# A change to a kernel

A Trainium2 kernel in raw Bass for eight cores. Each change is traced through the code before it is run; then its result is given, and at the end why.

## The inputs

From the reference program:

~~~python
D_MODEL = 1024
BATCH = 1
SEQ = 512
DEPTH = 1
MEM_LEN = 256
EPS = 1e-6
M_HEADS = 4
M_INNER = 2 * D_MODEL
M_HD = M_INNER // M_HEADS
M_CONV = 4
M_CHUNK = 128
A_HEADS = 8
A_QK = D_MODEL // 16
A_V = 2 * A_QK
A_WIDTH = A_HEADS * A_V
Q_BLOCK = 128
X_HEADS = 4
X_HD = D_MODEL // X_HEADS
X_WIDTH = X_HEADS * X_HD
REL_BUCKETS = 32
REL_MAX_DIST = 128
D_FF = 2816
N_BRANCH = 3
IN_SIZES = [M_INNER, M_INNER, M_HEADS, M_HEADS,
            A_HEADS * 2 * A_QK, A_HEADS * 2 * A_QK, A_WIDTH,
            X_WIDTH, N_BRANCH * D_MODEL]
IN_WIDTH = sum(IN_SIZES)
IN_SPLITS = [int(s) for s in np.cumsum(IN_SIZES)[:-1]]
kernel_name = 'hybrid_mlstm_diffattn_xattn_block'
~~~

The reference program's inputs, by name, type and shape, before any split over the cores:

~~~text
x: float32 [1, 512, 1024]
mem: float32 [1, 256, 1024]
positions: int32 [512]
rel_bias: float32 [32, 8]
ffn1_norm: float32 [1, 1024]
ffn1_w_gu: float32 [1, 1024, 5632]
ffn1_w_down: float32 [1, 2816, 1024]
mix_norm: float32 [1, 1024]
mem_norm: float32 [1, 1024]
w_in: float32 [1, 1024, 11272]
b_if: float32 [1, 8]
b_gate: float32 [1, 3072]
m_conv_w: float32 [1, 4, 2048]
m_conv_b: float32 [1, 2048]
m_wq: float32 [1, 4, 512, 512]
m_wk: float32 [1, 4, 512, 512]
m_wv: float32 [1, 4, 512, 512]
m_head_norm: float32 [1, 2048]
a_lam_q1: float32 [1, 64]
a_lam_k1: float32 [1, 64]
a_lam_q2: float32 [1, 64]
a_lam_k2: float32 [1, 64]
a_head_norm: float32 [1, 1024]
w_mem_kv: float32 [1, 1024, 2048]
w_branch_m: float32 [1, 2048, 1024]
w_branch_a: float32 [1, 1024, 1024]
w_branch_x: float32 [1, 1024, 1024]
w_out: float32 [1, 1024, 1024]
ffn2_norm: float32 [1, 1024]
ffn2_w_gu: float32 [1, 1024, 5632]
ffn2_w_down: float32 [1, 2816, 1024]
final_norm: float32 [1024]
~~~

## The kernel

This version passes the check below. Parts that the changes do not touch are left out, as marked.

~~~python
from contextlib import ExitStack
import numpy as np
import concourse.bass as bass
from concourse import mybir
F32 = mybir.dt.float32
F32R = mybir.dt.float32r
BF16 = mybir.dt.bfloat16
I32 = mybir.dt.int32
ALU = mybir.AluOpType
ACT = mybir.ActivationFunctionType
AX = mybir.AxisListType
CORES = 8
P = 128
S = 512
Q = S // CORES
OWN = slice(S - Q, S)
D = 1024
KD = D // P
NT = S // P
F = 2816
KF = F // P
COLS = 256
EPS = 1e-6
KB = 1024
MEM = 256
MT = MEM // P
M_HEADS = 4
M_INNER = 2 * D
M_HD = M_INNER // M_HEADS
MK = M_HD // P
XM = M_HEADS * MK
A_HEADS = 8
A_QK = 64
X_HEADS = 4
X_HD = D // X_HEADS
BUCKETS = 32
LAM_INIT = 0.2
M_SCALE = M_HD ** -0.5
A_SCALE = A_QK ** -0.5
X_SCALE = X_HD ** -0.5
HIDE = -1e30
KEYS4 = S // 4
QSTEP = 16
BSTEPS = Q // QSTEP
HALF = D // 2
C_XM, C_O, C_IF = 0, M_INNER, 2 * M_INNER
C_QA = C_IF + 2 * M_HEADS
C_KA, C_VA, C_QX, C_G = C_QA + D, C_QA + 2 * D, C_QA + 3 * D, C_QA + 4 * D
F_ROW = 32
GU = F // COLS
PARTS = ((0, 4), (4, 8), (8, GU))
LAST = len(PARTS) - 1
MEM_UNITS = (5, 6, 8, 9)
X_PARTS = ((0, 1), (1, 2), (2, 4), (4, 6), (6, 8))
AHEAD = 2
QA_HEAD = 2
GATE = {0: 0, 1: 1, 3: 2}
HI_SLOTS, HI_LATER = 3, 2
ROOT = {name: i + 1 for i, name in enumerate(("ffn1", "mem", "mix", "ffn2", "final"))}
def fill_blocks(h):
    if h + 1 < M_HEADS:
        return ("xm", 2 * (h + 1)), ("xm", 2 * (h + 1) + 1)
    return (("ka", 0), ("ka", 1)) if h + 1 == M_HEADS else (("ka", 2), ("ka", 3))
def next_fill(h):
    return fill_blocks(h + 1)[0] if h + 1 < M_HEADS else ("ka", 2)
def fill_shape(name):
    return name, f"w_{name[0]}", name[1], KD, COLS, True
def side_blocks(h):
    if h == QA_HEAD:
        return [(("qa", c), "w_qa", c, 2, D, False) for c in range(4)]
    return [(("g", GATE[h], c), "w_g", 4 * GATE[h] + c, 2, D, False) for c in range(4)]
def weight_blocks():
    order = []
    def split(name, tensor, index, kts=KD, cols=COLS):
        order.append((name, tensor, index, kts, cols, True))
    def plain(name, tensor, index, kts, cols):
        order.append((name, tensor, index, kts, cols, False))
# ... lines 78 to 92 left out
    for h in range(M_HEADS):
        if h:
            plain(("wv", h - 1), "wv", h - 1, MK, M_HD)
        f0, f1 = fill_blocks(h)
        order.append(fill_shape(f0))
        plain(("wq", h), "wq", h, MK, M_HD)
        for c in range(2):
            plain(("o", h, c), "w_o", 2 * h + c, 4, M_HD)
        plain(("wk", h), "wk", h, MK, M_HD)
        if h == 0:
            for c in range(4):
                plain(("xv", c), "w_xv", c, 4, 2 * X_HD)
        order.extend(side_blocks(h))
        order.append(fill_shape(f1))
    plain(("wv", M_HEADS - 1), "wv", M_HEADS - 1, MK, M_HD)
    for name in fill_blocks(M_HEADS):
        order.append(fill_shape(name))
    def values(half):
        for c in (2 * half, 2 * half + 1):
            plain(("va", c), "w_va", c, KD, COLS)
    def branch(name, lo, hi):
        for c in range(lo, hi):
            plain((name, c), f"w_{name}", c, 2, D)
# ... lines 116 to 130 left out
BLOCKS = weight_blocks()
NUMBER = {b[0]: n for n, b in enumerate(BLOCKS)}
SPLIT = [n for n, b in enumerate(BLOCKS) if b[5]]
SPLIT_NO = {n: i for i, n in enumerate(SPLIT)}
HALVED = [b[0] for b in BLOCKS if b[0][0] in ("down1", "xm", "ka")]
HALF_NO = {name: i for i, name in enumerate(HALVED)}
def hi_slots():
    held = [-1] * HI_SLOTS
    out = []
    for i, n in enumerate(SPLIT):
        later = i - SPLIT_NO[NUMBER[("if", 0)]] - 1
        slot = (later % HI_SLOTS) if later < 0 else later % HI_LATER
        out.append((slot, held[slot]))
        held[slot] = n
    return out
HI = hi_slots()
SLOTS = ([(144 + 8 * i, None) for i in range(4)] + [(136, ("up1", 3)), (192, ("if", 0))]
# ... lines 148 to 151 left out
def ring():
    held = [-1 if gate is None else NUMBER[gate] for _, gate in SLOTS]
    loads = [0] * len(SLOTS)
    out = []
    for n in range(len(BLOCKS)):
        slot = min((s for s in range(len(SLOTS)) if held[s] < n), key=lambda s: held[s])
        loads[slot] += 1 if n else 0
        out.append((slot, loads[slot], held[slot]))
        held[slot] = n
    return out
RING = ring()
TURNS = ["qx"] + [f"x{_h}" for _h in range(X_HEADS)]
# ... lines 164 to 166 left out
TURN = {n: i for i, n in enumerate(TURNS)}
ROWS = [n for n in TURNS if n[0] != "y" or n == "yx"]
ROW = {n: i for i, n in enumerate(ROWS)}
PAR = {}
# ... lines 171 to 175 left out
PAR_COLS = _col
C_IDENT, C_FOLD, C_MASK = 0, P, 2 * P
CONST_COLS = 2 * P + Q
def build(nc, t):
    with ExitStack() as ctx:
        build_in(nc, t, ctx)
def build_in(nc, t, ctx):
    def sem(name):
        return ctx.enter_context(nc.semaphore(name))
    base = -(-nc.sbuf_base // 64) * 64
    def at(name, kb, shape, dtype=F32):
        return nc.alloc_sbuf_tensor_at(name, shape, dtype, offset=base + int(kb * KB))
# ... lines 188 to 204 left out
    smalls = at("smalls", 116.5, [P, 64])
    eps_c = at("eps_c", 116.75, [P, 1])
    tokc = at("tokc", 116.8125, [P, NT, M_HEADS])
    lam4 = at("lam4", 118.625, [A_QK, 4])
# ... lines 209 to 253 left out
    xc = [at(f"xc{i}", (56.0625, 72.125)[i], [P, MK, S]) for i in range(2)]
    xm_tok = at("xm_tok", 80.125, [P, NT, M_HD])
    tok = [at(f"tok{i}", 96 + 2 * i, [P, HALF]) for i in range(2)]
    q_f = at("q_f", 100, [P, MK, Q])
# ... lines 258 to 286 left out
    ident_r = at("ident_r", 207, [P, P], F32R)
    fold = cst[:, C_FOLD:C_FOLD + P]
    stack = cst[:, C_FOLD:C_FOLD + Q]
    mask = cst[:, C_MASK:C_MASK + Q]
    bias_dram = nc.dram_tensor("bias_dram", [A_HEADS * 4, Q, KEYS4], F32, kind="Internal").ap()
    pair = [ctx.enter_context(nc.psum_tensor(f"pair{i}", [P, 2, S], F32)) for i in range(4)]
    def bank(b):
        return pair[b // 2][:, b % 2, :]
    def turned(b, tiles=MK):
        return bank(b)[:, 0:tiles * Q].rearrange("p (k q) -> p k q", q=Q)
    def pcol(name, k=0, n=1):
        return par[:, PAR[name][0] + k:PAR[name][0] + k + n]
    def half_rows(half):
        return slice(half * Q, (half + 1) * Q)
    def quarter(n):
        return slice(n * COLS, (n + 1) * COLS)
# ... lines 303 to 310 left out
    chain_d, chain_a = sem("chain_d"), sem("chain_a")
# ... lines 312 to 330 left out
    tok_made, y_tok_made, tok_turned, fm_made = sem("tok_made"), sem("y_tok_made"), sem("tok_turned"), sem("fm_made")
# ... lines 332 to 335 left out
    pv_ready, den_made = sem("pv_ready"), sem("den_made")
    y_sq_made, y_folded, rms_made = sem("y_sq_made"), sem("y_folded"), sem("rms_made")
    zeros_made, ka_made, xt2_summed, xt2_made = sem("zeros_made"), sem("ka_made"), sem("xt2_summed"), sem("xt2_made")
    a_scored, a_shifted, a_exp, a_mixed = sem("a_scored"), sem("a_shifted"), sem("a_exp"), sem("a_mixed")
# ... lines 340 to 352 left out
    def done(engine, name):
        engine.wait_ge(block_done, NUMBER[name] + 1)
    def tile_done(engine, name, j):
        if j == 0:
            engine.wait_ge(half_done, HALF_NO[name] + 1)
        else:
            done(engine, name)
# ... lines 360 to 383 left out
    def _(pool):
        pool.dma_start(pos_i[:, :], t["pos"]).then_inc(pos_loaded, 16)
        pool.dma_start(rb[:, :], t["rb"]).then_inc(pos_loaded, 16)
        pool.memset(ones[:, :], 1.0).then_inc(consts_made, 1)
        pool.memset(eps_c[:, :], EPS).then_inc(consts_made, 1)
        pool.memset(lamc[0:A_QK, :], 1.0).then_inc(consts_made, 1)
        pool.wait_ge(x_ready, KD)
# ... lines 391 to 421 left out
    def _(act):
        a = nc.scalar
        chain = [0]
        def link(ins):
            chain[0] += 1
            ins.then_inc(chain_a, 1)
            act.wait_ge(chain_a, chain[0])
        def hi(n):
            kts, cols = BLOCKS[n][3:5]
            slot, loads, _ = RING[n]
            i = SPLIT_NO[n]
            act.wait_ge(raw_loaded[slot], 16 * loads)
            hi_slot, before = HI[i]
            if before >= 0:
                act.wait_ge(block_done, before + 1)
            a.activation(w_hi[hi_slot][:, 0:kts * cols], w_raw[slot][:, 0:kts * cols], ACT.Copy)\
                .then_inc(hi_made, 1)
        def ahead(name):
            hi(SPLIT[SPLIT_NO[NUMBER[name]] + AHEAD])
        def hi_of(name):
            hi(NUMBER[name])
        def ln_table():
            link(a.activation(smalls[:, 49:50], eps_c[:, 0:1], ACT.Ln))
        def rsqrt_mean(count, out, ln, src, n):
            ln_table()
            act.wait_ge(norm_summed, count)
            link(a.activation(ln, src, ACT.Ln, bias=eps_c[:, 0:1], scale=1.0 / n))
            a.activation(out, ln, ACT.Exp, scale=-0.5).then_inc(root_made, 1)
        act.wait_ge(consts_made, 3)
        a.activation(smalls[:, 48:49], eps_c[:, 0:1], ACT.Square)
        act.wait_ge(gains_loaded, 16)
        def x_hi(k):
            for g, (k0, k1) in enumerate(X_PARTS):
                if k == k0:
                    act.wait_ge(x_loaded[g], 16)
            a.activation(h_hl[:, 0, k, :], xT[:, k, :], ACT.Copy, scale=pcol("ffn1_norm", k)).then_inc(x_hi_made, 1)
        for k in range(0, KD, 2):
            x_hi(k)
# ... lines 460 to 470 left out
        def bias_step(i):
            act.wait_ge(bias_summed, i + 1)
            if i:
                act.wait_ge(bias_stored, 64 * i)
            a.activation(bias_out[:, :], bank(7), ACT.Identity, bias=rb_base).then_inc(bias_made, 1)
        def mem_rows(n):
            act.wait_ge(mem_turned, n + 1)
            a.activation(mem_tok[:, n // 2, n % 2 * HALF:(n % 2 + 1) * HALF], bank(6), ACT.Copy).then_inc(mem_tok_made, 1)
        def gate_act(i):
            act.wait_ge(gate_scaled, i + 1)
            a.activation(gate_s[:, :, :], gate_s[:, :, :], ACT.Silu).then_inc(gate_made, 1)
        ahead(("gate1", 0))
        gate_act(0)
        for p, (lo, hi_) in enumerate(PARTS):
# ... lines 485 to 504 left out
            for m in range(KD):
                if m % 2 == 0:
                    ahead(("down1", p, m // 2))
                if p == LAST:
                    act.wait_ge(x_added, p * KD + m + 1)
                    a.activation(h_hl[:, 0, m, :], xT[:, m, :], ACT.Copy, scale=pcol("mix_norm", m)).then_inc(h_hi_made, 1)
                    if m >= 3:
                        act.wait_ge(mix_sq_added, m - 2)
# ... lines 513 to 518 left out
        def rows(name, src):
            i = ROW[name]
            if i >= 2:
                act.wait_ge(tok_turned, TURN[ROWS[i - 2]] + 1)
            a.activation(tok[i % 2][:, 0:src.shape[1]], src, ACT.Copy).then_inc(tok_made, 1)
        def tap3(x):
            h, e = divmod(x, MK)
            act.wait_ge(xm_made, x + 1)
            a.activation(xc[h % 2][:, e, :], xm_f[h % 2][:, e, 3:3 + S], ACT.Identity, bias=pcol("m_conv_b", x),
                         scale=pcol("m_conv_w", 16 * 3 + x)).then_inc(tap_made, 1)
        def silu(x):
            h, e = divmod(x, MK)
            act.wait_ge(conv_made, x + 1)
            a.activation(xc[h % 2][:, e, :], xc[h % 2][:, e, :], ACT.Silu).then_inc(silu_made, 1)
        def token_major(h, st):
            act.wait_ge(xt_turned, NT * h + st + 1)
            a.activation(xm_tok[:, st, :], bank(2), ACT.Copy).then_inc(xt_made, 1)
# ... lines 536 to 538 left out
        act.wait_ge(g_scaled, 1)
        a.activation(g_i[:, :], g_t[0:M_HEADS, :], ACT.Identity, bias=bif[:, 0:1])
        link(a.activation(g_f[:, :], g_t[F_ROW:F_ROW + M_HEADS, :], ACT.Copy))
        link(a.activation(g_f[:, :], g_f[:, :], ACT.Identity, bias=bif[:, 1:2]))
        link(a.activation(g_a[:, :], g_f[:, :], ACT.Abs))
        link(a.activation(g_a[:, :], g_a[:, :], ACT.Exp, scale=-1.0))
        a.activation(g_a[:, :], g_a[:, :], ACT.Ln, bias=ones[0:M_HEADS, 0:1]).then_inc(g_pre, 1)
        tap3(0)
        tap3(1)
        done(act, ("qx", 3))
        rows("qx", bank(3))
        tap3(2)
        act.wait_ge(g_rows_made, 1)
        a.activation(g_own[:, 1:3, :], g_own[:, 1:3, :], ACT.Exp).then_inc(g_em_made, 1)
        tap3(3)
        hi_of(("xm", 2))
        for h in range(2):
            done(act, ("xk", h))
            rows(f"x{h}", bank(3 - h % 2))
        silu(0)
        silu(1)
        for h in range(2, X_HEADS):
            done(act, ("xk", h))
            rows(f"x{h}", bank(3 - h % 2))
        act.wait_ge(w_arg, 1)
        a.activation(wT[:, :, :, :], wT[:, :, :, :], ACT.Exp).then_inc(w_made, 1)
        silu(2)
        silu(3)
        def x_exps():
            act.wait_ge(x_max, 1)
            for p in range(2):
                ins = a.activation(p_x[:, p, :], bank(3)[:, p * MEM:(p + 1) * MEM], ACT.Exp,
                                   bias=smalls[:, 18 + p:19 + p], scale=X_SCALE, accum_out=smalls[:, 20 + p:21 + p])
            ins.then_inc(x_exp, 1)
        def x_turns():
            act.wait_ge(x_turned, 1)
            a.activation(x_T[:, :, :, :].rearrange("p a b c -> p (a b c)"), bank(3), ACT.Copy).then_inc(x_T_made, 1)
        def pm_copy(n):
            act.wait_ge(pm_summed, n + 1)
            a.activation(pm[n // 2][:, n % 2 * 2:n % 2 * 2 + 2, :],
                         bank(2 + n % 2).rearrange("p (k c) -> p k c", k=2), ACT.Copy).then_inc(pm_made, 1)
        def head_sq(h):
            done(act, ("wv", h))
            act.wait_ge(den_made, h + 1)
            a.activation(junk[:, :], bank(3)[:, 0:COLS], ACT.Square, scale=smalls[:, 36:37],
                         accum_out=smalls[:, 40:41]).then_inc(y_sq_made, 1)
        def head_rms(h):
            act.wait_ge(y_folded, h + 1)
            link(a.activation(smalls[:, 41:42], bank(7)[:, 386:387], ACT.Ln, bias=eps_c[:, 0:1], scale=1.0 / M_HD))
            a.activation(smalls[:, 42:43], smalls[:, 41:42], ACT.Exp, scale=-0.5).then_inc(rms_made, 1)
        for h in range(M_HEADS):
            f0, f1 = fill_blocks(h)
            more = h + 1 < M_HEADS
            x0 = MK * (h + 1)
            def after_tile(f, j):
                if more:
                    tap3(x0 + 2 * f + j)
            if h:
                act.wait_ge(pv_ready, h)
                rows(f"p{h - 1}", bank(6)[:, COLS:])
            after_tile(0, 0)
            if h:
                head_sq(h - 1)
            if more:
                silu(x0)
            after_tile(0, 1)
            if h:
                head_rms(h - 1)
            else:
                x_exps()
            done(act, ("wq", h))
            rows(f"q{h}", bank(5)[:, 0:COLS])
            if more:
                silu(x0 + 1)
            done(act, ("o", h, 1))
            if h:
                act.wait_ge(y_tok_made, h)
            a.activation(o_f[:, :], bank(4)[:, 0:COLS], ACT.Sigmoid).then_inc(o_made, 1)
            if h == 0:
                x_turns()
                for n in range(4):
                    pm_copy(n)
            token_major(h, 0)
            done(act, ("wk", h))
            rows(f"k{h}", bank(5)[:, 0:COLS])
            token_major(h, 1)
            if h == 0:
                done(act, ("xv", 3))
                rows("yx", bank(3))
            hi_of(f1)
            token_major(h, 2)
            if h == QA_HEAD:
                done(act, ("qa", 3))
                rows("qa", bank(4))
            else:
                act.wait_ge(g_added, GATE[h] + 1)
                a.activation(g_sig[:, GATE[h], :], g_sig[:, GATE[h], :], ACT.Sigmoid).then_inc(g_sig_made, 1)
            hi_of(next_fill(h))
            after_tile(1, 0)
            token_major(h, 3)
            act.wait_ge(scored, h + 1)
            a.activation(s_row[:, :], bank(6)[:, 0:COLS], ACT.Copy).then_inc(s_row_made, 1)
            if more:
                silu(x0 + 2)
            after_tile(1, 1)
            if more:
                silu(x0 + 3)
        def exps(e):
            act.wait_ge(a_shifted, e + 1)
            a.activation(probs[e % 2][:, :], probs[e % 2][:, :], ACT.Exp, bias=smalls[:, 8 + e % 2:9 + e % 2],
                         scale=A_SCALE, accum_out=smalls[:, 10 + e % 2:11 + e % 2]).then_inc(a_exp, 1)
        def x_tok_copy(i):
            act.wait_ge(xt2_summed, i + 1)
            st, c = divmod(i, 2)
            a.activation(x_tok[:, st, c * HALF:(c + 1) * HALF], bank(2 - i % 2 * 2), ACT.Copy,
                         scale=r_tok[:, st:st + 1]).then_inc(xt2_made, 1)
        def xa_copy(n):
            act.wait_ge(xa_summed, n + 1)
            half, p = divmod(n, 4)
            a.activation(xa[half][:, 2 * p:2 * p + 2, :, :],
                         bank(1 - n % 2).rearrange("p (k h q) -> p k h q", k=2, q=Q), ACT.Copy).then_inc(xa_made, 1)
        def a_rms(half):
            done(act, ("va", 2 * half + 1))
            sq2, ln2 = smalls[:, 24 + 2 * half:26 + 2 * half], smalls[:, 56 + 2 * half:58 + 2 * half]
            for j in range(2):
                ins = a.activation(junk[:, j * P:(j + 1) * P], bank(4 + half)[:, j * P:(j + 1) * P], ACT.Square,
                                   accum_out=sq2[:, j:j + 1])
                if j:
                    link(ins)
            link(a.activation(ln2, sq2, ACT.Ln, bias=eps_c[:, 0:1], scale=1.0 / P))
            a.activation(smalls[:, 28 + 2 * half:30 + 2 * half], ln2, ACT.Exp, scale=-0.5).then_inc(a_r_made, 1)
        act.wait_ge(pv_ready, M_HEADS)
        rows(f"p{M_HEADS - 1}", bank(6)[:, COLS:])
        hi_of(("ka", 3))
        head_sq(M_HEADS - 1)
        head_rms(M_HEADS - 1)
        exps(0)
        exps(1)
# ... lines 677 to 693 left out
        def mg_copy(n):
            act.wait_ge(mg_turned, n + 1)
            a.activation(mg[:, 4 * n:4 * n + 4, :], turned(6 + n), ACT.Copy).then_inc(mg_made, 1)
        def rms(first, out):
            for n in range(2):
                act.wait_ge(x2_made, first + n + 1)
                a.activation(m_t[:, quarter(n)], xo[:, quarter(n)], ACT.Square,
                             accum_out=smalls[:, 43 + n:44 + n]).then_inc(x2_sq_made, 1)
            ln_table()
            act.wait_ge(x2_folded, first // 2 + 1)
            link(a.activation(smalls[:, 45:46], bank(7)[:, 386:387], ACT.Ln, bias=eps_c[:, 0:1], scale=1.0 / D))
            a.activation(out, smalls[:, 45:46], ACT.Exp, scale=-0.5).then_inc(root_made, 1)
        mg_copy(0)
        mg_copy(1)
        rms(0, smalls[:, 46:47])
        act.wait_ge(root_made, ROOT["ffn2"])
        def act2_copy(i):
            act.wait_ge(act2_turned, i + 1)
            a.activation(act2_T[:, 2 * i:2 * i + 2, :], turned(2 + i % 2, 2), ACT.Copy).then_inc(act2_ready, 1)
        for i in range(GU + 1):
            if i < GU:
                done(act, ("gu2", i, 1))
                if i >= 2:
                    act.wait_ge(act2_made, i - 1)
                a.activation(gs2[i % 2][:, :], bank(i % 2)[:, 0:P], ACT.Silu, scale=smalls[:, 46:47])\
                    .then_inc(g2_silu, 1)
            if i:
# ... lines 721 to 723 left out
    def _(dve):
        v = nc.vector
        chain = [0]
        def link(ins):
            chain[0] += 1
            ins.then_inc(chain_d, 1)
            dve.wait_ge(chain_d, chain[0])
        def lo(n):
            kts, cols = BLOCKS[n][3:5]
            slot, i = RING[n][0], SPLIT_NO[n]
            dve.wait_ge(hi_made, i + 1)
            w = slice(0, kts * cols)
            v.tensor_tensor(w_lo[slot][:, w], w_raw[slot][:, w], w_hi[HI[i][0]][:, w].bitcast(F32), ALU.subtract)\
                .then_inc(lo_made, 1)
        def ahead(name):
            lo(SPLIT[SPLIT_NO[NUMBER[name]] + AHEAD])
        def lo_of(name):
            lo(NUMBER[name])
        def cols_bc(cols, tiles):
            return cols.unsqueeze(2).to_broadcast([P, tiles, Q])
# ... lines 744 to 779 left out
        def bias_step(i):
            if i >= 2:
                dve.wait_ge(bias_summed, i - 1)
            v.tensor_tensor(past[i % 2][:, :, :],
                            pq_s[:, i * QSTEP:(i + 1) * QSTEP].unsqueeze(2).to_broadcast([P, QSTEP, KEYS4]),
                            pk_s[:, :].unsqueeze(1).to_broadcast([P, QSTEP, KEYS4]), ALU.is_ge).then_inc(past_made, 1)
        def x_lo(k0, k1):
            for k in range(k0, k1):
                dve.wait_ge(x_hi_made, k + 1)
                v.scalar_tensor_tensor(out=h_hl[:, 1, k, :], in0=xT[:, k, :], scalar=pcol("ffn1_norm", k),
                                       in1=h_hl[:, 0, k, :].bitcast(F32), op0=ALU.mult, op1=ALU.subtract)\
                    .then_inc(x_ready, 1)
        def first_part(k):
            w = slice(k * COLS, (k + 2) * COLS)
            last = k + 2 == KD
            dve.wait_ge(hi_made if last else first_hi, 1 if last else k // 2 + 1)
            v.tensor_tensor(w_lo[RING[0][0]][:, w], w_raw[RING[0][0]][:, w], w_hi[HI[0][0]][:, w].bitcast(F32),
                            ALU.subtract).then_inc(lo_made if last else first_lo, 1)
        def scale_gate(i):
            done(dve, ("gate1", i))
            if i:
                dve.wait_ge(act_made, i)
            v.tensor_tensor(gate_s[:, :, :], pair[0][:, :, :], r_both, ALU.mult).then_inc(gate_scaled, 1)
# ... lines 803 to 817 left out
        def add_square(m):
            dve.wait_ge(mix_sq_made, m + 1)
            if m > 1:
                dve.wait_ge(mix_sq_added, m - 1)
            v.tensor_tensor(sq_sum[:, :], sq_sum[:, :], sqb[m % 2][:, :], ALU.add).then_inc(mix_sq_added, 1)
# ... lines 823 to 880 left out
        def xm_copy(x):
            h, e = divmod(x, MK)
            tile_done(dve, ("xm", x // 2), x % 2)
            v.tensor_tensor(xm_f[h % 2][:, e, 3:3 + S], bank(x % 2), valid[:, :], ALU.mult).then_inc(xm_made, 1)
        def taps(x):
            h, e = divmod(x, MK)
            dve.wait_ge(tap_made, x + 1)
            for tap in range(3):
                ins = v.scalar_tensor_tensor(out=xc[h % 2][:, e, :], in0=xm_f[h % 2][:, e, tap:tap + S],
                                             scalar=pcol("m_conv_w", 16 * tap + x), in1=xc[h % 2][:, e, :],
                                             op0=ALU.mult, op1=ALU.add)
                if tap < 2:
                    link(ins)
            ins.then_inc(conv_made, 1)
        def turned_copy(name, dst, b=7, tiles=MK):
            dve.wait_ge(tok_turned, TURN[name] + 1)
            v.tensor_copy(dst, turned(b, tiles)).then_inc(fm_made, 1)
# ... lines 898 to 904 left out
        link(v.scalar_tensor_tensor(out=g_a[:, :], in0=g_f[:, :], scalar=0.0, in1=g_a[:, :], op0=ALU.min,
                                    op1=ALU.subtract))
# ... lines 907 to 944 left out
        def x_softmax():
            dve.wait_ge(x_scored, 1)
            link(v.tensor_reduce(smalls[:, 16:18], bank(3).rearrange("p (a m) -> p a m", a=2), AX.X, ALU.max))
            v.tensor_scalar(smalls[:, 18:20], smalls[:, 16:18], -X_SCALE, None, ALU.mult).then_inc(x_max, 1)
            dve.wait_ge(x_exp, 1)
            link(v.reciprocal(smalls[:, 22:24], smalls[:, 20:22]))
            for p in range(2):
                ins = v.tensor_scalar(x_mix[:, p, :], ident, smalls[:, 22 + p:23 + p], None, ALU.mult)
            ins.then_inc(x_mixed, 1)
        def yx_copy():
            dve.wait_ge(tok_turned, TURN["yx"] + 1)
            for p in range(2):
                ins = v.tensor_copy(yx[:, 4 * p:4 * p + 4, :].rearrange("p (a j) q -> p j a q", a=2),
                                    bank(7)[:, p * MEM:(p + 1) * MEM].rearrange("p (j a q) -> p j a q", j=2, a=2))
            ins.then_inc(fm_made, 1)
        def pv_copy(h):
            dve.wait_ge(pv_ready, h + 1)
            den, d = bank(7)[:, 384:385], smalls[:, 38:39]
            link(v.scalar_tensor_tensor(out=d, in0=den, scalar=-1.0, in1=em_c[:, h:h + 1], op0=ALU.mult, op1=ALU.max))
            link(v.tensor_tensor(d, den, d, ALU.max))
            v.reciprocal(smalls[:, 36:37], d).then_inc(den_made, 1)
            turned_copy(f"p{h}", pv_f[:, :, :])
        def y_tok(h):
            dve.wait_ge(o_made, h + 1)
            dve.wait_ge(rms_made, h + 1)
            rr = smalls[:, 37:38]
            link(v.tensor_tensor(rr, smalls[:, 36:37], smalls[:, 42:43], ALU.mult))
            v.scalar_tensor_tensor(out=y_t[:, :], in0=bank(3)[:, 0:COLS], scalar=rr, in1=o_f[:, :], op0=ALU.mult,
                                   op1=ALU.mult).then_inc(y_tok_made, 1)
        def y_m(h):
            dve.wait_ge(tok_turned, TURN[f"y{h}"] + 1)
            v.tensor_tensor(ym[:, MK * h:MK * (h + 1), :], turned(7), cols_bc(pcol("m_head_norm", MK * h, MK), MK),
                            ALU.mult).then_inc(fm_made, 1)
        def qa_copy():
            dve.wait_ge(zeros_made, 1)
            dve.wait_ge(tok_turned, TURN["qa"] + 1)
            for half in range(2):
                r = half_rows(half)
                ins = v.tensor_copy(qa_bd[r, :, r], turned(7, A_HEADS)[r])
            ins.then_inc(fm_made, 1)
        def ka_copy(e):
            tile_done(dve, ("ka", e // 2), e % 2)
            v.tensor_tensor(ka[e][:, :], bank(e % 2), mix_rinv[:, :], ALU.mult).then_inc(ka_made, 1)
        for h in range(M_HEADS):
            f0, f1 = fill_blocks(h)
            more = h + 1 < M_HEADS
            x0 = MK * (h + 1)
            if h:
                pv_copy(h - 1)
            else:
                turned_copy("x2", qk_x[:, 2, :, :], tiles=KD)
                turned_copy("x3", qk_x[:, 3, :, :], tiles=KD)
            if more:
                xm_copy(x0)
                taps(x0)
                xm_copy(x0 + 1)
            else:
                ka_copy(0)
                ka_copy(1)
            if h == 0:
                x_softmax()
            if h:
                y_tok(h - 1)
            if more:
                taps(x0 + 1)
            turned_copy(f"q{h}", q_f[:, :, :])
            if h:
                y_m(h - 1)
            turned_copy(f"k{h}", qk_f[:, :, :])
            lo_of(f1)
            if h == 0:
                yx_copy()
            if h != QA_HEAD:
                if h == 0:
                    dve.wait_ge(bg_loaded, 32)
                b = GATE[h]
                done(dve, ("g", b, 3))
                v.tensor_tensor(g_sig[:, b, :], bank(4), g_sig[:, b, :], ALU.add).then_inc(g_added, 1)
            lo_of(next_fill(h))
            if h == QA_HEAD:
                qa_copy()
            if more:
                xm_copy(x0 + 2)
                taps(x0 + 2)
            else:
                ka_copy(2)
            dve.wait_ge(s_turned, h + 1)
            if h == 0:
                dve.wait_ge(w_made, 1)
            for half in range(2):
                st = slice(2 * half, 2 * half + 2)
                keys = bank(6)[:, COLS:].rearrange("p (j a q) -> p a j q", a=2, q=Q)[:, half]
                ins = v.scalar_tensor_tensor(out=s_w[:, st, :], in0=keys, scalar=M_SCALE, in1=wT[:, h, st, :],
                                             op0=ALU.mult, op1=ALU.mult)
            ins.then_inc(sw_made, 1)
            if more:
                xm_copy(x0 + 3)
                taps(x0 + 3)
            else:
                ka_copy(3)
        def shift(e):
            dve.wait_ge(a_scored, e + 1)
            dve.wait_ge(bias_loaded[e % 4], 32 * (e // 4 + 1))
            if e >= 2:
                dve.wait_ge(a_turned, e - 1)
            top = smalls[:, 12 + e % 2:13 + e % 2]
            link(v.tensor_tensor_reduce(probs[e % 2][:, :], bank(4 + e % 2), bias_sb[e % 4][:, :], 1.0, HIDE * 10,
                                        ALU.add, ALU.max, top))
            v.tensor_scalar(smalls[:, 8 + e % 2:9 + e % 2], top, -A_SCALE, None, ALU.mult).then_inc(a_shifted, 1)
        def mix(e):
            dve.wait_ge(a_exp, e + 1)
            r = smalls[:, 14 + e % 2:15 + e % 2]
            link(v.reciprocal(r, smalls[:, 10 + e % 2:11 + e % 2]))
            link(v.tensor_tensor(r, r, lamc[:, :], ALU.mult))
            v.tensor_scalar(probs[e % 2][:, :], probs[e % 2][:, :], r, None, ALU.mult).then_inc(a_mixed, 1)
        def a_sum(e):
            dve.wait_ge(a_turned, e + 1)
            two = bank(6 + e % 2).rearrange("p (k a q) -> p k a q", a=2, q=Q)
            v.tensor_reduce(a_T[e // 4][:, :, e % 4, :], two.rearrange("p k a q -> p k q a"), AX.X, ALU.add)\
                .then_inc(a_T_made, 1)
        def a_norm(half):
            dve.wait_ge(a_r_made, half + 1)
            rr = smalls[:, 28 + 2 * half:30 + 2 * half].unsqueeze(2).to_broadcast([P, 2, P])
            v.tensor_tensor(a_row[half][:, :].rearrange("p (j c) -> p j c", c=P),
                            bank(4 + half)[:, 0:COLS].rearrange("p (j c) -> p j c", c=P), rr, ALU.mult)\
                .then_inc(a_row_made, 1)
        def ya_copy(half):
            dve.wait_ge(ya_turned, half + 1)
            v.tensor_tensor(ya[:, 4 * half:4 * half + 4, :], turned(6 + half),
                            cols_bc(par[:, PAR_COLS + 4 * half:PAR_COLS + 4 * half + 4], 4), ALU.mult)\
                .then_inc(ya_made, 1)
# ... lines 1076 to 1080 left out
        shift(1)
        y_tok(M_HEADS - 1)
        mix(0)
        mix(1)
# ... lines 1085 to 1140 left out
    def _(pe):
        mm = nc.tensor.matmul
        def take(name):
            n = NUMBER[name]
            kts, cols = BLOCKS[n][3:5]
            slot, i = RING[n][0], SPLIT_NO[n]
            pe.wait_ge(lo_made, i + 1)
            return (w_hi[HI[i][0]][:, 0:kts * cols].rearrange("p (k c) -> p k c", c=cols),
                    w_lo[slot][:, 0:kts * cols].rearrange("p (k c) -> p k c", c=cols))
        def product(out, wh, wl, xh, xl, first, last):
            mm(out, wh, xh, start=first, stop=False)
            mm(out, wh, xl, start=False, stop=False)
            return mm(out, wl, xh, start=False, stop=last)
        def own(name, out, x, k0=0, first=True, last=True, heads=None):
            n = NUMBER[name]
            kts, cols = BLOCKS[n][3:5]
            slot, loads, _ = RING[n]
            pe.wait_ge(raw_loaded[slot], 16 * loads)
            w = w_raw[slot][:, 0:kts * cols].rearrange("p (k h c) -> p k h c", k=kts, h=2)
            for k in range(kts):
                for half in range(2):
                    tile = x(k0 + k) if heads is None else x[:, k, heads + half, :]
                    ins = mm(out[half_rows(half), :], tile, w[:, k, half, :], start=first and k == 0,
                             stop=last and k == kts - 1, tile_position=(0, half * Q))
            ins.then_inc(block_done, 1)
        def h_tile(k):
            return h_own[:, k, :]
# ... lines 1168 to 1195 left out
        def tile_of(name, j, out, x_hl, late=None, ready=None):
            wh, wl = take(name)
            kts = BLOCKS[NUMBER[name]][3]
            c = slice(j * P, (j + 1) * P)
            for k in range(kts):
                if late and k == kts - 3:
                    late()
                if ready:
                    ready(k)
                ins = product(out, wh[:, k, c], wl[:, k, c], x_hl[:, 0, k, :], x_hl[:, 1, k, :], k == 0, k == kts - 1)
            ins.then_inc(block_done if j else half_done, 1)
        def both_tiles(name, ready):
            wh, wl = take(name)
            kts = BLOCKS[NUMBER[name]][3]
            for k in range(kts):
                ready(k)
                for j in range(2):
                    c = slice(j * P, (j + 1) * P)
                    ins = product(bank(4 + j), wh[:, k, c], wl[:, k, c], act_hl[:, 0, k, :], act_hl[:, 1, k, :], k == 0,
                                  k == kts - 1)
                    if k == kts - 1:
                        ins.then_inc(block_done if j else half_done, 1)
        def mem_turn(n):
            if n == 0:
                pe.wait_ge(mem_f_made, KD)
            else:
                pe.wait_ge(mem_tok_made, n)
            pe.wait_ge(x_added, KD * (1 if n < 2 else 2))
            for j in range(4):
                ins = nc.tensor.transpose(bank(6)[:, j * P:(j + 1) * P],
                                          mem_f[:, n % 2 * 4 + j, n // 2 * P:(n // 2 + 1) * P], ident)
            ins.then_inc(mem_turned, 1)
        pe.wait_ge(consts_made, 3)
        def bias_step(i):
            pe.wait_ge(past_made, i + 1)
            if i:
                pe.wait_ge(bias_made, i)
            for j in range(4):
                for part in range(3):
                    ins = mm(bank(7)[j * 32:(j + 1) * 32, :], step_b[part][:, :],
                             past[i % 2][:, 4 * j:4 * j + 4, :].rearrange("p q c -> p (q c)"), start=part == 0,
                             stop=part == 2, tile_position=(0, 32 * j))
            ins.then_inc(bias_summed, 1)
        def gate_block(i):
            if i:
                pe.wait_ge(gate_scaled, i)
                all_tokens(("gate1", i), [pair[0][:, j, :] for j in range(2)], h_hl)
# ... lines 1243 to 1252 left out
        def x_sum():
            pe.wait_ge(sq_added, 1)
            mm(bank(4), ones[:, :], sq[:, 0, :], start=True, stop=True).then_inc(norm_summed, 1)
        for p, (lo, hi) in enumerate(PARTS):
            for i in range(lo, hi):
# ... lines 1258 to 1260 left out
                if i == 0:
                    pe.wait_ge(pos_made, 1)
                    mm(bank(6), sign_row[:, :], pos_r[:, :], start=True, stop=True).then_inc(pos_spread, 1)
                elif i < BSTEPS:
                    bias_step(i - 1)
                if i == 2:
                    pe.wait_ge(mem_sq_added, 1)
                    mm(bank(5)[:, 0:MEM], ones[:, :], mem_sq[:, 0, :], start=True, stop=True).then_inc(norm_summed, 1)
                if i in MEM_UNITS:
                    mem_turn(MEM_UNITS.index(i))
# ... lines 1271 to 1274 left out
            def act_tile(k):
                pe.wait_ge(act_ready, lo + k // 2 + 1)
# ... lines 1277 to 1290 left out
        def xm_tile(x, late=None):
            if x < 2:
                pe.wait_ge(gate_scaled, GU)
            else:
                pe.wait_ge(xm_made, x - 1)
            tile_of(("xm", x // 2), x % 2, bank(x % 2), h_hl, late)
        def ka_tile(e, late=None):
            c, j = divmod(e, 2)
            if c:
                pe.wait_ge(ka_made, e - 1)
            else:
                pe.wait_ge(xm_made, XM - 1 + j)
            tile_of(("ka", c), j, bank(j), h_hl, late)
        pe.wait_ge(x_added, KD * LAST + 5)
        all_tokens(("if", 0), [bank(4)], h_hl, (h_ready, 0))
        pe.wait_ge(mix_sq_added, KD - 1)
        mm(bank(2), ones[:, :], sq_sum[:, :], start=True, stop=True).then_inc(norm_summed, 1)
        pe.wait_ge(x_added, KD * len(PARTS))
        for k in range(KD):
            half, j = k % 2, k // 2
            ins = mm(bank(6)[half_rows(half), j * P:(j + 1) * P], xT[:, k, OWN], ident, start=True, stop=True,
                     tile_position=(0, half * Q))
        ins.then_inc(xo_turned, 1)
# ... lines 1314 to 1316 left out
        for j in range(2):
            ins = mm(bank(6)[:, j:j + 1], lam4[:, 2 * j:2 * j + 1].to_broadcast([A_QK, P]), lam4[:, 2 * j + 1:2 * j + 2],
                     start=True, stop=True)
        ins.then_inc(lam_summed, 1)
        xm_tile(1)
# ... lines 1322 to 1327 left out
        def xk_block(h):
            if h == 0:
                pe.wait_ge(fm_made, TURN["qx"] + 1)
            elif h == 1:
                pe.wait_ge(root_made, ROOT["mix"])
            else:
                pe.wait_ge(tok_made, ROW[f"x{h - 2}"] + 1)
            own(("xk", h), bank(3 - h % 2), lambda k: q_x[:, 2 * h + k, :])
# ... lines 1336 to 1342 left out
        for st in range(NT):
            ins = mm(bank(6)[:, NT * M_HEADS + st:NT * M_HEADS + st + 1], mix_rinv[0:1, st * P:(st + 1) * P],
                     ones[0:1, 0:1], start=True, stop=True)
        ins.then_inc(g_turned, 1)
        turn("x0")
# ... lines 1348 to 1352 left out
        for h in range(M_HEADS):
            mm(bank(6)[:, h * Q:(h + 1) * Q], ident[0:M_HEADS, h:h + 1].to_broadcast([M_HEADS, P]), g_own[:, 0, :],
               start=True, stop=True)
        mm(bank(5)[:, 0:M_HEADS], g_own[:, 1:3, :].rearrange("h c q -> h (c q)"), ident[0:M_HEADS, 0:M_HEADS],
           start=True, stop=True).then_inc(g_spread, 1)
        def x_scores():
            pe.wait_ge(fm_made, TURN["x3"] + 1)
            pe.wait_ge(tok_made, ROW["x3"] + 1)
            for p in range(2):
                for k in range(KD):
                    for half in range(2):
                        ins = mm(bank(3)[half_rows(half), p * MEM:(p + 1) * MEM], qk_x[:, 2 * p + half, k, :],
                                 mem_f[:, k, :], start=k == 0, stop=k == KD - 1, tile_position=(0, half * Q))
            ins.then_inc(x_scored, 1)
        def x_turn():
            pe.wait_ge(x_mixed, 1)
            for p in range(2):
                for i in range(MT):
                    c0 = (p * MT + i) * P
                    ins = mm(bank(3)[:, c0:c0 + P], p_x[:, p, i * P:(i + 1) * P], x_mix[:, p, :], start=True, stop=True)
            ins.then_inc(x_turned, 1)
        def pm_sum(n):
            if n == 0:
                pe.wait_ge(x_T_made, 1)
                pe.wait_ge(mem_tok_made, 4)
            if n >= 2:
                pe.wait_ge(pm_made, n - 1)
            for j in range(2):
                k = 2 * n + j
                for i in range(MT):
                    ins = mm(bank(2 + n % 2)[:, j * COLS:(j + 1) * COLS], mem_tok[:, i, k * P:(k + 1) * P],
                             x_T[:, :, i, :], start=i == 0, stop=i == MT - 1)
            ins.then_inc(pm_summed, 1)
        def xv_block(c):
            p, k0 = c // 2, c % 2 * 4
            pe.wait_ge(pm_made, 4)
            n = NUMBER[("xv", c)]
            slot, loads, _ = RING[n]
            pe.wait_ge(raw_loaded[slot], 16 * loads)
            w = w_raw[slot][:, :].rearrange("p (k h c) -> p k h c", k=4, h=2)
            for k in range(4):
                for half in range(2):
                    e = 2 * p + half
                    ins = mm(bank(3)[half_rows(half), p * X_HD:(p + 1) * X_HD], pm[k0 // 4][:, k, e * Q:(e + 1) * Q],
                             w[:, k, half, :], start=k0 + k == 0, stop=k0 + k == KD - 1, tile_position=(0, half * Q))
            ins.then_inc(block_done, 1)
        def token_major(h, st):
            n = NT * h + st
            if n:
                pe.wait_ge(xt_made, n)
            for e in range(MK):
                ins = nc.tensor.transpose(bank(2)[:, e * P:(e + 1) * P],
                                          xm_f[h % 2][:, e, 3 + st * P:3 + (st + 1) * P], ident)
            ins.then_inc(xt_turned, 1)
        def head_num(h):
            if h == 0:
                pe.wait_ge(tok_made, ROW["yx"] + 1)
            pe.wait_ge(fm_made, TURN[f"p{h}"] + 1)
            own(("wv", h), bank(3)[:, 0:COLS], lambda k: pv_f[:, k, :])
        def head_fold(h):
            pe.wait_ge(y_sq_made, h + 1)
            mm(bank(7)[:, 386:387], fold, smalls[:, 40:41], start=True, stop=True).then_inc(y_folded, 1)
        for h in range(M_HEADS):
            def fill_tile(f, j, late=None):
                if h + 1 < M_HEADS:
                    xm_tile(MK * (h + 1) + 2 * f + j, late)
                else:
                    ka_tile(2 * f + j, late)
            fill_tile(0, 0, lambda: turn(f"p{h - 1}" if h else "x2"))
            if h:
                head_num(h - 1)
            else:
                turn("x3")
            fill_tile(0, 1)
            if h:
                head_fold(h - 1)
            else:
                x_scores()
            pe.wait_ge(silu_made, MK * (h + 1))
            if h == 0:
                pe.wait_ge(w_arg, 1)
            own(("wq", h), bank(5)[:, 0:COLS], lambda k: xc[h % 2][:, k, OWN])
            if h and h - 1 != QA_HEAD:
                pe.wait_ge(g_sig_made, h)
            own(("o", h, 0), bank(4)[:, 0:COLS], h_tile, 0, True, False)
            if h == 0:
                x_turn()
            turn(f"q{h}")
            own(("o", h, 1), bank(4)[:, 0:COLS], h_tile, 4, False, True)
            if h == 0:
                for n in range(4):
                    pm_sum(n)
                pe.wait_ge(pm_made, 3)
            token_major(h, 0)
            pe.wait_ge(fm_made, TURN[f"q{h}"] + 1)
            own(("wk", h), bank(5)[:, 0:COLS], lambda k: q_f[:, k, :])
            if h:
                turn(f"y{h - 1}")
            token_major(h, 1)
            if h == 0:
                for c in range(4):
                    xv_block(c)
            pe.wait_ge(o_made, h + 1)
            for c, b in enumerate(side_blocks(h)):
                if c == 2:
                    turn(f"k{h}")
                    token_major(h, 2)
                if c == 3 and h == 0:
                    turn("yx")
# ... lines 1462 to 1465 left out
            for k in range(MK):
                for half in range(2):
                    ins = mm(bank(6)[half_rows(half), 0:COLS], qk_f[:, k, :],
                             xc[h % 2][:, k, half * COLS:(half + 1) * COLS], start=k == 0, stop=k == MK - 1,
                             tile_position=(0, half * Q))
            ins.then_inc(scored, 1)
            def turn_scores():
                pe.wait_ge(s_row_made, h + 1)
                for j in range(2):
                    ins = nc.tensor.transpose(bank(6)[:, COLS + j * P:COLS + (j + 1) * P], s_row[:, j * P:(j + 1) * P],
                                              ident)
                ins.then_inc(s_turned, 1)
# ... lines 1478 to 1481 left out
            for st in range(NT):
                x_rows = xm_tok[:, st, :].rearrange("p (j a c) -> p a j c", a=2, c=P)
                for half in range(2):
                    mm(pv[half_rows(half), :, :], s_w[:, st, :], x_rows[:, half], start=st == 0, stop=st == NT - 1,
                       tile_position=(0, half * Q))
            for st in range(NT):
                for half in range(2):
                    ins = mm(bank(7)[half_rows(half), 384:385], s_w[:, st, :], ones[:, 0:1], start=st == 0,
                             stop=st == NT - 1, tile_position=(0, half * Q))
            ins.then_inc(pv_ready, 1)
        def scores(e):
            pe.wait_ge(ka_made, e + 1)
            if e == 0:
                pe.wait_ge(fm_made, TURN["qa"] + 1)
                pe.wait_ge(g_sig_made, 3)
            if e >= 2:
                pe.wait_ge(a_shifted, e - 1)
            mm(bank(4 + e % 2), qa_bd[:, e, :], ka[e][:, :], start=True, stop=True).then_inc(a_scored, 1)
        def turn_probs(e):
            pe.wait_ge(a_mixed, e + 1)
            if e >= 2:
                pe.wait_ge(a_T_made, e - 1)
            elif e == 1:
                pe.wait_ge(fm_made, TURN[f"y{M_HEADS - 1}"] + 1)
            for k in range(NT):
                ins = nc.tensor.transpose(bank(6 + e % 2)[:, k * P:(k + 1) * P], probs[e % 2][:, k * P:(k + 1) * P], ident)
            ins.then_inc(a_turned, 1)
        def turn_x(i):
            st, c = divmod(i, 2)
            if i >= 2:
                pe.wait_ge(xt2_made, i - 1)
            elif i == 1:
                pe.wait_ge(ka_made, 7)
            for j in range(4):
                for part in range(2):
                    ins = mm(bank(2 - i % 2 * 2)[:, j * P:(j + 1) * P],
                             h_hl[:, part, 4 * c + j, st * P:(st + 1) * P], ident_r[:, :], start=part == 0, stop=part == 1)
            ins.then_inc(xt2_summed, 1)
        def mix_x(n):
# ... lines 1521 to 1526 left out
            for j in range(2):
                k = 2 * p + j
                for st in range(NT):
                    ins = mm(bank(1 - n % 2)[:, j * COLS:(j + 1) * COLS], x_tok[:, st, k * P:(k + 1) * P],
                             a_T[half][:, st, :, :].rearrange("p h q -> p (h q)"), start=st == 0, stop=st == NT - 1)
            ins.then_inc(xa_summed, 1)
        def va_block(half, j):
            pe.wait_ge(xa_made, 4 * half + 4)
            pe.wait_ge(a_shifted, 7 + half)
            own(("va", 2 * half + j), bank(4 + half)[:, j * P:(j + 1) * P], xa[half], heads=2 * j)
        def turn_heads(half):
            pe.wait_ge(a_row_made, half + 1)
            pe.wait_ge(a_T_made, A_HEADS)
            for j in range(2):
                ins = nc.tensor.transpose(bank(6 + half)[:, j * P:(j + 1) * P], a_row[half][:, j * P:(j + 1) * P], ident)
            ins.then_inc(ya_turned, 1)
        def bm_block(m):
            if m == 0:
                pe.wait_ge(y_tok_made, M_HEADS)
            elif m == 6:
                pe.wait_ge(fm_made, TURN[f"y{M_HEADS - 1}"] + 1)
            own(("bm", m), bank(3), lambda k: ym[:, k, :], 2 * m, m == 0, m == 7)
        def bx_block(c):
            own(("bx", c), bank(2), lambda k: yx[:, k, :], 2 * c, c == 0, c == 3)
# ... lines 1551 to 1605 left out
        def turn_rows(b, src, n):
            for j in range(2):
                c = n * COLS + j * P
                ins = nc.tensor.transpose(bank(b)[:, j * P:(j + 1) * P], src[:, c:c + P], ident)
            return ins
# ... lines 1611 to 1620 left out
        def fold_x(first):
            pe.wait_ge(x2_sq_made, first + 2)
            for n in range(2):
                ins = mm(bank(7)[:, 386:387], fold, smalls[:, 43 + n:44 + n], start=n == 0, stop=n == 1)
            ins.then_inc(x2_folded, 1)
        def turn_act(i):
            pe.wait_ge(act2_made, i + 1)
            if i >= 2:
                pe.wait_ge(act2_ready, i - 1)
            nc.tensor.transpose(bank(2 + i % 2)[:, 0:P], act2[i % 2][:, :], ident).then_inc(act2_turned, 1)
# ... lines 1631 to 1646 left out
def column_blocks(w, cols):
    rows, n = w.shape
    return np.ascontiguousarray(w.reshape(rows // P, P, n // cols, cols).transpose(2, 1, 0, 3))
def halved(w):
    rows, n = w.shape
    return w.reshape(rows, n // (2 * P), 2, P).transpose(0, 2, 1, 3).reshape(rows, n)
def own_blocks(w, kts):
    rows, n = w.shape
    return np.ascontiguousarray(w.reshape(-1, kts, P, n).transpose(0, 2, 1, 3))
def head_blocks(w):
    return np.concatenate([own_blocks(halved(x), MK) for x in w])
def feature_major(a):
    return np.ascontiguousarray(a.T.reshape(-1, P, a.shape[0]).transpose(1, 0, 2))
def bucket_starts():
    n = np.arange(1, 256)
    large = 16 + (np.log(np.maximum(n, 1) / np.float32(16)) / np.log(128 / 16) * 16).astype(np.int32)
    bucket = np.where(n < 16, n, np.minimum(large, BUCKETS - 1))
    first = [0.5] + [float(n[np.argmax(bucket >= b)]) for b in range(1, BUCKETS)]
    return np.tile(np.array(first, np.float32), 4).reshape(P, 1)
def constants():
    slot, q = np.arange(P)[:, None], np.arange(Q)[None, :]
    eye, own = np.eye(P, dtype=np.float32), np.eye(Q, dtype=np.float32)
    hidden = np.where(slot <= P - Q + q, 0.0, HIDE).astype(np.float32)
    return np.concatenate([eye, np.tile(own, (2, 2)), hidden], axis=1)
def layer_arrays(a):
# ... lines 1672 to 1675 left out
    gu2 = a["ffn2_w_gu"].reshape(D, 2, GU, 2, P).transpose(0, 2, 3, 1, 4).reshape(D, GU, 2 * COLS)
    w_o = w_in[:, C_O:C_IF].reshape(D, M_HEADS, M_HD)
    w_g = w_in[:, C_G:].reshape(D, 3, D)
    out = {
# ... lines 1680 to 1706 left out
    before = np.concatenate([rb[0:1], rb[:-1]])
    first = np.tile(np.repeat(rb[0], 4), 4).reshape(P, 1)
    out["rb"] = np.concatenate([np.tile(rb, (4, 1)), np.tile(before, (4, 1)), first, bucket_starts()], axis=1)
    return {n: np.ascontiguousarray(x) for n, x in out.items()}
def core_arrays(a, core):
    def rotated(x):
        return np.roll(x, -Q * (core + 1), axis=0)
    valid = (np.arange(S) >= S - Q * (core + 1)).astype(np.float32)
    return {"xT": feature_major(rotated(a["x"])), "pos": rotated(a["positions"]).reshape(1, S),
            "valid": np.ascontiguousarray(np.tile(valid, (P, 1)))}
def kernel(**inputs):
# ... lines 1718 to 1727 left out
    t = {name: nc.dram_tensor(f"in_{name}", x.shape, _mybir.dt.from_np(x.dtype), kind="ExternalInput").ap()
         for name, x in maps[0].items()}
    t["out"] = nc.dram_tensor("out", (Q, D), F32, kind="ExternalOutput").ap()
# ... lines 1731 to 1735 left out
~~~

## The check

Each version is built for the chip and then run in the instruction-level simulator with its race detector on. The run must end, and the outputs must be finite and agree with the reference within bounds. A version can fail by a data race, a semaphore race, a deadlock, NaN or inf, wrong values, a read of memory that it has not written, or a refusal by the build. The simulator fills memory that was never written with NaN and refuses most reads of bytes that still belong to an earlier tile.

## Change 1, to the kernel above

~~~diff
--- before.py
+++ after.py
@@ -584,7 +584,7 @@
                          accum_out=smalls[:, 40:41]).then_inc(y_sq_made, 1)
         def head_rms(h):
             act.wait_ge(y_folded, h + 1)
-            link(a.activation(smalls[:, 41:42], bank(7)[:, 386:387], ACT.Ln, bias=eps_c[:, 0:1], scale=1.0 / M_HD))
+            link(a.activation(smalls[:, 41:42], bank(3)[:, COLS:COLS + 1], ACT.Ln, bias=eps_c[:, 0:1], scale=1.0 / M_HD))
             a.activation(smalls[:, 42:43], smalls[:, 41:42], ACT.Exp, scale=-0.5).then_inc(rms_made, 1)
         for h in range(M_HEADS):
             f0, f1 = fill_blocks(h)
@@ -602,12 +602,12 @@
             if more:
                 silu(x0)
             after_tile(0, 1)
-            if h:
-                head_rms(h - 1)
-            else:
+            if h == 0:
                 x_exps()
             done(act, ("wq", h))
             rows(f"q{h}", bank(5)[:, 0:COLS])
+            if h:
+                head_rms(h - 1)
             if more:
                 silu(x0 + 1)
             done(act, ("o", h, 1))
@@ -1003,12 +1003,11 @@
                 ka_copy(1)
             if h == 0:
                 x_softmax()
-            if h:
-                y_tok(h - 1)
             if more:
                 taps(x0 + 1)
             turned_copy(f"q{h}", q_f[:, :, :])
             if h:
+                y_tok(h - 1)
                 y_m(h - 1)
             turned_copy(f"k{h}", qk_f[:, :, :])
             lo_of(f1)
@@ -1411,7 +1410,7 @@
             own(("wv", h), bank(3)[:, 0:COLS], lambda k: pv_f[:, k, :])
         def head_fold(h):
             pe.wait_ge(y_sq_made, h + 1)
-            mm(bank(7)[:, 386:387], fold, smalls[:, 40:41], start=True, stop=True).then_inc(y_folded, 1)
+            mm(bank(3)[:, COLS:COLS + 1], fold, smalls[:, 40:41], start=True, stop=True).then_inc(y_folded, 1)
         for h in range(M_HEADS):
             def fill_tile(f, j, late=None):
                 if h + 1 < M_HEADS:
~~~

### Trace

1. Hunks in order.
 - ACT `head_rms` reads `bank(3)[:, COLS:COLS + 1]` (column 256) in place of `bank(7)[:, 386:387]`.
 - The ACT head loop moves `head_rms(h - 1)` from before `done(act, ("wq", h))` to after `rows(f"q{h}", ...)`; `x_exps()` keeps its place under `h == 0`.
 - The DVE loop moves `y_tok(h - 1)` from before `taps(x0 + 1)` to after `turned_copy(f"q{h}")`, just before `y_m(h - 1)`.
 - PE `head_fold` writes bank 3 column 256. Semaphores: `y_sq_made`, `y_folded`, `rms_made`, `y_tok_made`.

2. Does the fold's `start=True` damage y in bank 3? `head_num` runs `own(("wv", h), bank(3)[:, 0:COLS], ...)` with first and last both true, so its group over 4 k tiles is closed when the fold issues. The Trainium skill's PSUM page says `first_mm` clears bits over the bank, not data. Columns 0 to 255 stay, column 256 is overwritten, and nothing later adds to the old group: the next wv starts with its own flag. Operand: fp32, one column, 128 partitions, byte 1024 of a 2048-byte bank, so it is legal and in bounds.

3. Does the fold collide with ACT's square read of bank 3? `pe.wait_ge(y_sq_made, h + 1)` stands before it, and that increment is on the last instruction reading `bank(3)[:, 0:COLS]`. DVE reads bank 3 only in `y_tok`, after `rms_made`. `rms_made` follows the Ln through `link`, and the Ln follows `y_folded`. So the order is square, fold, Ln, Exp, y_tok, each with a semaphore.

4. Trip h=1, PE: fill tile, `head_num(0)`, fill tile, `head_fold(0)` (waits y_sq_made 1), wq to bank 5, o to bank 4, turn q1, o, `token_major` in bank 2, wk in bank 5, turn y0. No printed line writes bank 3 until `head_num(1)` in trip 2, which waits `fm_made` for p1. DVE gives that after y_tok(0), y_m(0) and the later copies, hence after ACT's Ln read. The body of `turn` is left out; `turned_copy` and `y_m` read its result from bank 7.

5. Why could ACT's later read be unsafe in bank 7? Turn q needs `tok_made` from `rows(q)`, now ahead of head_rms, so PE would write bank 7 while ACT reads it. Both fold accesses left bank 7, so this does not occur.

6. Does the move form a cycle? Trip h=1, ACT: head_sq(0), silu(4), tap3(5), done wq1, rows q1, head_rms(0) waiting y_folded 1, silu(5), done o(1,1), then wait y_tok_made 1. PE issues the fold before wq1, so y_folded is reachable. DVE: pv_copy(0), tile copies, taps(5) needing tap_made 6 (issued before rows q1), turned_copy q1 needing turn q1, then y_tok(0) needing o_made 1 (trip 0) and rms_made 1. PE reaches turn q1 without y_tok: its printed waits are g_sig_made 1 and raw_loaded. wk1 needs only the q1 copy. ACT's silu(5) needs conv_made 6 from taps(5), now ahead of y_tok. No cycle.

7. Trip h=3: fill tiles are ka, `ka_copy(0)` and `ka_copy(1)` run, no taps. `own(("o", 3, 0))` skips g_sig_made since h-1 is QA_HEAD. rows q3, head_rms(2), y_tok(2), y_m(2) keep the same order, with rms_made 3 and y_tok_made 3.

8. Are the shared buffers overwritten too early? `o_f` is rewritten after `y_tok_made, h`. smalls 36 is rewritten by pv_copy(h), later on DVE than y_tok(h-1), with waited links between. smalls 40 is rewritten by head_sq(h), after head_rms(h-1) saw the fold. smalls 42 is rewritten in trip h+1, after ACT's y_tok_made wait in trip h. `y_t` for y1 is written after y_m(0) waited the y0 turn. Each has a closing wait.

9. Trip h=0 and the tail. In trip 0 bank 3 serves x_scores, x_turn, pm and xv, and `head_num(0)` waits `tok_made` for yx. After the loop ACT runs head_sq(3), head_rms(3); DVE runs y_tok(3) after shift(1). `bm_block(0)` next writes bank 3 after `y_tok_made, M_HEADS`. Printed turn_x and mix_x use banks 2, 0 and 1. The head_num(3) and head_fold(3) call sites are not printed, but the helper's own waits hold.

10. Weighing: no fault found. The riskiest new access is the fold's write into the bank that still holds y; `pe.wait_ge(y_sq_made, h + 1)` closes it against ACT, and `rms_made` closes it against DVE. The forecast is a pass, with the unseen `turn` body as the remaining doubt.

Verdict before the run: it passes the check (chance of passing: 90 in 100).

### Result

The version passed the check. It also gave the right result on a Trainium2 chip.

## Why change 1 passed

A near version failed with a data race:

~~~text
PsumBankConflict: PSUM bank conflict (core 0): PE WRITE(pair3) and the earlier Activation READ(pair3) both use PSUM bank 7, partitions 0-31, and nothing orders them: the earlier instruction is Activation instruction #172 and engine PE is only synchronized with Activation instructions through #171.
Prior Instruction I-968 : ACT Activation wait:S[y_folded]>=1 out=[dt.float32@smalls_66_set+41:[[64, 128], [1, 1]]] in=[dt.float32@pair3_set+898:[[1024, 128], [1, 1]], dt.float32@eps_c_67_set:[[1, 128], [1, 1]], 0.001953125, 0] func=ActivationFunctionType.Ln  update:S[chain_a]++1
[cut]
~~~

From that version to this one:

~~~diff
--- before.py
+++ after.py
@@ -585,5 +585,5 @@
         def head_rms(h):
             act.wait_ge(y_folded, h + 1)
-            link(a.activation(smalls[:, 41:42], bank(7)[:, 386:387], ACT.Ln, bias=eps_c[:, 0:1], scale=1.0 / M_HD))
+            link(a.activation(smalls[:, 41:42], bank(3)[:, COLS:COLS + 1], ACT.Ln, bias=eps_c[:, 0:1], scale=1.0 / M_HD))
             a.activation(smalls[:, 42:43], smalls[:, 41:42], ACT.Exp, scale=-0.5).then_inc(rms_made, 1)
         for h in range(M_HEADS):
@@ -1411,5 +1411,5 @@
         def head_fold(h):
             pe.wait_ge(y_sq_made, h + 1)
-            mm(bank(7)[:, 386:387], fold, smalls[:, 40:41], start=True, stop=True).then_inc(y_folded, 1)
+            mm(bank(3)[:, COLS:COLS + 1], fold, smalls[:, 40:41], start=True, stop=True).then_inc(y_folded, 1)
         for h in range(M_HEADS):
             def fill_tile(f, j, late=None):
~~~

The order moved in this change is the risk. ACT now issues `rows(f"q{h}", bank(5)[:, 0:COLS])` before `head_rms(h - 1)`, so the `tok_made` count that the q turn needs can arrive before ACT has read the folded sum. The turn's result lies in bank 7, as `turned_copy` reads it with `b=7`.

In the near version the fold and its Ln read still used `bank(7)[:, 386:387]`. The message shows exactly that: a PE write on bank 7 against the earlier Ln read waiting on `y_folded`, with PE synchronized with Activation only through #171 while the read is #172. The PE instruction is not named; likely it belongs to turn q, whose body is not printed. Different columns do not help, because the PSUM page's rule is per bank and quadrant.

Here both accesses use `bank(3)[:, COLS:COLS + 1]`. PE writes it after `pe.wait_ge(y_sq_made, h + 1)`. The next printed bank 3 write, `head_num(h)`, waits `fm_made` for `p{h}`, which DVE gives after `y_tok(h - 1)` waited `rms_made`. The last head is held by `pe.wait_ge(y_tok_made, M_HEADS)` in `bm_block(0)`. The fold's `start=True` clears bits, not y's data.

The trace in hindsight. The forecast was right. Steps 3, 4 and 5 decided it: square, fold, Ln and y_tok are ordered in bank 3, the next write there is held by `fm_made`, and step 5 named the bank 7 overlap that the near version then met. Step 8 holds for smalls 42: in trip h+1 `head_rms(h)` rewrites it, and trip h's wait `act.wait_ge(y_tok_made, h)` covers `y_tok(h - 1)`, its reader. Step 6 has wrong indices: with `MK` = 4 and `x0 = MK * (h + 1)`, trip h=1 runs silu(8), tap3(9), taps(9) and silu(9), with tap_made 10 and conv_made 10; silu(4), tap3(5), tap_made 6 and conv_made 6 belong to trip 0. Step 6 also leaves out PE's printed wait for silu_made 8 before wq1, which ACT's silus of trip 0 meet. Step 3 is too wide where it says that DVE reads bank 3 only in `y_tok`: `x_softmax` reads `bank(3)` too, in trip 0, before any fold. The order of the instructions is the same with these corrections, so the verdict stands. The body of `turn` was left out; the result settles that no deadlock or bank conflict comes from it, and the chip run gave the right values.

To carry over. When an engine's PSUM read is moved behind the copy that releases another engine's next write, check by bank, not by column, whether that write can now overlap the read. If the value moves to another bank, check that bank's next writer and any closed data that `start=True` must leave intact.
